# A change to a kernel

A Trainium2 kernel in Tile. Each change is traced through the code before it is run; then its result is given, and at the end why.

## The inputs

From the reference program:

~~~python
D_MODEL = 1024
BATCH = 1
SEQ = 256
DEPTH = 2
HEAD_DIM = 64
A_HEADS = 8
A_WIDTH = A_HEADS * HEAD_DIM
B_WIDTH = 512
C_GROUPS = 4
C_WIDTH = 512
D_HEADS = 8
D_WIDTH = D_HEADS * HEAD_DIM
MOBA_BLOCK = 256
MOBA_TOPK = 3
MOBA_Q_CHUNK = 128
CONV_K = 31
SGU_CHUNK = 128
SB_Q_BLOCK = 128
D_FF = 2816
ROPE_THETA = 10000.0
RMS_EPS = 1e-6
LN_EPS = 1e-5
N_EVEN = (DEPTH + 1) // 2
N_ODD = DEPTH // 2
AB_IN = 3 * A_WIDTH + 2 * B_WIDTH
CD_IN = 2 * C_WIDTH + 3 * D_WIDTH
kernel_name = "hybrid_moba_conv_gmlp_stickbreak_trunk"
_first_inputs = setup_inputs
_narrow_inputs = setup_inputs
_drawn_inputs = setup_inputs
def setup_inputs(seed: int = 0) -> dict:
    key = jax.random.key(seed)
    ks = jax.random.split(key, 17)
    f32 = jnp.float32
    nrm = lambda k, shape, s: jax.random.normal(k, shape, f32) * s
    return {
        'x': jax.random.normal(ks[0], (BATCH, SEQ, D_MODEL), f32),
        'norm_g': 1.0 + nrm(ks[1], (DEPTH, 6, D_MODEL), 0.02),
        'ffn_w_gate': nrm(ks[2], (DEPTH, 2, D_MODEL, D_FF), D_MODEL ** -0.5),
        'ffn_w_up': nrm(ks[3], (DEPTH, 2, D_MODEL, D_FF), D_MODEL ** -0.5),
        'ffn_w_down': nrm(ks[4], (DEPTH, 2, D_FF, D_MODEL), D_FF ** -0.5),
        'ab_w_in': nrm(ks[5], (N_EVEN, D_MODEL, AB_IN), D_MODEL ** -0.5),
        'ab_w_out': nrm(ks[6], (N_EVEN, A_WIDTH + B_WIDTH, D_MODEL), (A_WIDTH + B_WIDTH) ** -0.5),
        'conv_w': nrm(ks[7], (N_EVEN, CONV_K, B_WIDTH), CONV_K ** -0.5),
        'conv_b': nrm(ks[8], (N_EVEN, B_WIDTH), 0.02),
        'conv_ln_g': 1.0 + nrm(ks[9], (N_EVEN, B_WIDTH), 0.02),
        'conv_ln_b': nrm(ks[10], (N_EVEN, B_WIDTH), 0.02),
        'cd_w_in': nrm(ks[11], (N_ODD, D_MODEL, CD_IN), D_MODEL ** -0.5),
        'cd_w_out': nrm(ks[12], (N_ODD, C_WIDTH + D_WIDTH, D_MODEL), (C_WIDTH + D_WIDTH) ** -0.5),
        'sgu_ln_g': 1.0 + nrm(ks[13], (N_ODD, C_WIDTH), 0.02),
        'sgu_ln_b': nrm(ks[14], (N_ODD, C_WIDTH), 0.02),
        'sgu_w': nrm(ks[15], (N_ODD, C_GROUPS, SGU_CHUNK, SGU_CHUNK), SGU_CHUNK ** -0.5),
        'sgu_b': 1.0 + nrm(ks[16], (N_ODD, C_GROUPS, SGU_CHUNK), 0.02),
    }
def setup_inputs(seed=0):
    import zlib
    import numpy as np
    out = dict(_first_inputs(seed))
    spreads = {}
    factors = {}
    for name, (base, spread) in spreads.items():
        noise = np.random.default_rng([zlib.crc32(name.encode()), seed]).standard_normal(out[name].shape)
        drawn = base * np.exp(spread * noise) if base else spread * noise
        out[name] = __import__('jax').numpy.asarray(drawn.astype(out[name].dtype))
    for name, factor in factors.items():
        out[name] = (out[name] * factor).astype(out[name].dtype)
    return out
def setup_inputs(seed=0):
    out = dict(_narrow_inputs(seed))
    wider = {'conv_ln_g': 3.53, 'conv_ln_b': 3.83, 'sgu_ln_g': 12.0, 'sgu_ln_b': 12.0, 'sgu_b': 9.97}
    for name, times in wider.items():
        mean = out[name].mean()
        out[name] = (mean + times * (out[name] - mean)).astype(out[name].dtype)
    return out
def setup_inputs(seed=0):
    import zlib
    import numpy as np
    out = dict(_drawn_inputs(seed))
    spreads = {}
    factors = {}
    for name, (base, spread) in spreads.items():
        noise = np.random.default_rng([zlib.crc32(name.encode()), seed]).standard_normal(out[name].shape)
        drawn = base * np.exp(spread * noise) if base else spread * noise
        out[name] = __import__('jax').numpy.asarray(drawn.astype(out[name].dtype))
    for name, factor in factors.items():
        out[name] = (out[name] * factor).astype(out[name].dtype)
    return out
~~~

## The kernel

This version passes the check below.

~~~python
import math
from contextlib import ExitStack
import numpy as np
import concourse.bass as bass
import concourse.tile as tile
from concourse import mybir
from concourse._compat import with_exitstack
F32 = mybir.dt.float32
F32R = mybir.dt.float32r
BF16 = mybir.dt.bfloat16
AF = mybir.ActivationFunctionType
ALU = mybir.AluOpType
AX = mybir.AxisListType
P = 128
D = 1024
KD = D // P
FF = 2816
FC = 256
NFC = FF // FC
NH = 8
HD = 64
CW = 512
TAPS = 31
PAD = TAPS - 1
NEG = -1e30
PRE_SCALE = 1.0 / 32.0
NW = 12
NRAW = 3
SIDE, EARLY = 13, 5
C_ID, C_ONES, C_MEAN, C_CAUSW, C_ROPE, C_MNEG, C_MSTRICT = 0, 128, 256, 384, 512, 768, 1024
C_KEEP, C_END = 768, 1280
def f32v(ap):
    return ap.bitcast(F32)
@with_exitstack
def trunk(ctx, tc, x, norm_g, w_gate, w_up, w_down, ab_in, ab_out, conv_w, conv_b, conv_g, conv_bb,
          cd_in, cd_out, sgu_g, sgu_b, sgu_w, sgu_bs, consts, out):
    nc = tc.nc
    cp = ctx.enter_context(tc.tile_pool(name="cp", bufs=1))
    wp = ctx.enter_context(tc.tile_pool(name="wp", bufs=1))
    sp = ctx.enter_context(tc.tile_pool(name="sp", bufs=1))
    pp = ctx.enter_context(tc.tile_pool(name="pp", bufs=1, space=bass.MemoryType.PSUM))
    def ps_acc(name, t):
        return pp.tile([P, 512], F32, tag=f"acc{t}", name=name, bufs=2)
    def ps_mm(name):
        return pp.tile([P, 512], F32, tag="mm", name=name, bufs=2)
    def ps_tr(name):
        return pp.tile([P, 512], F32, tag="tr", name=name, bufs=2)
    xs = [cp.tile([P, D], F32, name=f"x{t}") for t in range(2)]
    cst = cp.tile([P, C_KEEP], F32, name="cst")
    ident = cst[:, C_ID:C_ID + P]
    ones = cst[:, C_ONES:C_ONES + P]
    meanw = cst[:, C_MEAN:C_MEAN + P]
    causw = cst[:, C_CAUSW:C_CAUSW + P]
    mhalf = cp.tile([P, 1], F32, name="mhalf")
    nc.gpsimd.memset(mhalf, -0.5)
    early = cp.tile([P, 1], F32, name="early")
    nc.scalar.activation(early, mhalf, AF.Silu)
    def prep(loads, name):
        raw = wp.tile([P, 2048], F32, tag="raw", name=f"raw_{name}", bufs=NRAW)
        for dst, src in loads(raw):
            nc.sync.dma_start(dst, src)
        units = []
        for u in range(2):
            hi = wp.tile([P, 1024], F32R, tag="hi", name=f"hi{u}_{name}", bufs=NW)
            lo = wp.tile([P, 1024], F32R, tag="lo", name=f"lo{u}_{name}", bufs=NW)
            r = raw[:, u * 1024:(u + 1) * 1024]
            nc.scalar.activation(hi, r, AF.Copy)
            nc.vector.tensor_tensor(lo, r, f32v(hi), op=ALU.subtract)
            units.append((hi, lo))
        return units
    def prep_gu(l, j, c):
        units = []
        for half in range(2):
            def loads(raw):
                v = raw.rearrange("p (k g f) -> p k g f", k=4, g=2)
                rows = slice(half * 512, half * 512 + 512)
                cols = slice(c * FC, (c + 1) * FC)
                if (l, j, c, half) == (0, 0, 0, 0):
                    return [(v[:, k:k + 2, g, :], w[l, j, half * 512 + k * P:half * 512 + (k + 2) * P, cols].rearrange("(k p) f -> p k f", p=P))
                            for k in (0, 2) for g, w in ((0, w_gate), (1, w_up))]
                return [(v[:, :, g, :], w[l, j, rows, cols].rearrange("(k p) f -> p k f", p=P))
                        for g, w in ((0, w_gate), (1, w_up))]
            units += prep(loads, f"gu{l}{j}_{c}_{half}")
        return [(hi[:, o:o + 512], lo[:, o:o + 512]) for hi, lo in units for o in (0, 512)]
    def prep_in(w, c, name):
        units = []
        for half in range(2):
            def loads(raw):
                v = raw.rearrange("p (k f) -> p k f", k=4)
                return [(v, w[0, half * 512:half * 512 + 512, c * 512:(c + 1) * 512].rearrange("(k p) f -> p k f", p=P))]
            units += prep(loads, f"{name}_{c}_{half}")
        return [(hi[:, o:o + 512], lo[:, o:o + 512]) for hi, lo in units for o in (0, 512)]
    def prep_rows(w, r0, name):
        def loads(raw):
            v = raw.rearrange("p (k f) -> p k f", k=2)
            return [(v, w[r0:r0 + 256, :].rearrange("(k p) f -> p k f", p=P))]
        return prep(loads, name)
    def mm3(ps, xh, xl, wh, wl, first, last):
        nc.tensor.matmul(ps, xh, wh, start=first, stop=False)
        nc.tensor.matmul(ps, xh, wl, start=False, stop=False)
        nc.tensor.matmul(ps, xl, wh, start=False, stop=last)
    def transposes(src, name, n=4):
        ps = ps_tr(name)
        for i in range(n):
            nc.tensor.transpose(ps[:, i * P:(i + 1) * P], src[:, i * P:(i + 1) * P], ident)
        return ps
    def split(ps, hi, lo):
        nc.scalar.activation(hi, ps, AF.Copy)
        nc.vector.tensor_tensor(lo, ps, f32v(hi), op=ALU.subtract)
    def xT_tiles(t, name):
        hi = sp.tile([P, KD, P], F32R, tag=f"xh{t}", name=f"xh{t}_{name}")
        lo = sp.tile([P, KD, P], F32R, tag=f"xl{t}", name=f"xl{t}_{name}")
        return hi, lo
    def in_turn(dst, src):
        tc.keep_in_program_order(nc.sync.dma_start(dst, src))
    def row_of(row, n):
        return bass.AP(tensor=row.tensor, offset=row.offset, ap=[[0, P], [1, n]])
    def g_row(l, i):
        g = sp.tile([P, D], F32, tag="g", name=f"g{l}_{i}", bufs=2)
        in_turn(g, row_of(norm_g[l, i], D))
        return g
    def rstd_of(s, eps, name):
        v = sp.tile([P, 2], F32, tag="rv", name=f"v_{name}", bufs=4)
        nc.vector.tensor_scalar(v[:, 0:1], s[:, 0:1], s[:, 1:2], eps, op0=ALU.add, op1=ALU.add)
        nc.gpsimd.tensor_tensor(v[:, 1:2], v[:, 0:1], mhalf, op=ALU.pow)
        return v[:, 1:2]
    def pre_norm(t, g, name):
        s = sp.tile([P, 2], F32, tag="rs", name=f"s2_{name}{t}", bufs=4)
        hi, lo = xT_tiles(t, name)
        for j in range(2):
            c = slice(j * 512, (j + 1) * 512)
            y = sp.tile([P, 512], F32, tag="y", name=f"y{j}_{name}{t}", bufs=2)
            nc.vector.tensor_tensor(y, xs[t][:, c], g[:, c], op=ALU.mult)
            ps = transposes(y, f"xT{j}_{name}{t}")
            split(ps, hi[:, 4 * j:4 * j + 4].rearrange("p a b -> p (a b)"), lo[:, 4 * j:4 * j + 4].rearrange("p a b -> p (a b)"))
        for j in range(2):
            c = slice(j * 512, (j + 1) * 512)
            junk = sp.tile([P, 512], F32, tag="y", name=f"j2{j}_{name}{t}", bufs=2)
            nc.scalar.activation(junk, xs[t][:, c], AF.Square, scale=PRE_SCALE, accum_out=s[:, j:j + 1])
        return hi, lo, rstd_of(s, 1e-6, f"p{name}{t}")
    def post_norm(t, acc, g, half, name, last=False):
        sc = PRE_SCALE * (2.0 if half else 1.0)
        eps = 1e-6 * (4.0 if half else 1.0)
        s = sp.tile([P, 2], F32, tag="rs", name=f"s1_{name}{t}", bufs=4)
        tg = sp.tile([P, D], F32, tag="tg", name=f"tg_{name}{t}", bufs=1)
        for j in range(2):
            junk = sp.tile([P, 512], F32, tag="y", name=f"j1{j}_{name}{t}", bufs=2)
            nc.scalar.activation(junk, acc[j], AF.Square, scale=sc, accum_out=s[:, j:j + 1])
        r = rstd_of(s, eps, f"q{name}{t}")
        for j in range(2):
            nc.vector.tensor_tensor(tg[:, j * 512:(j + 1) * 512], acc[j], g[:, j * 512:(j + 1) * 512], op=ALU.mult)
        n = 4 if last else 2
        for j in range(n):
            c = slice(j * D // n, (j + 1) * D // n)
            nc.vector.scalar_tensor_tensor(xs[t][:, c], tg[:, c], r, xs[t][:, c], op0=ALU.mult, op1=ALU.add)
            if last:
                nc.sync.dma_start(out[0, t * P:(t + 1) * P, c], xs[t][:, c])
    def rows_product(t, acc, hi, lo, kts, units, first, last):
        for j in range(2):
            for i, kt in enumerate(kts):
                wh, wl = units[i]
                mm3(acc[j], hi[:, kt, :], lo[:, kt, :], wh[:, j * 512:(j + 1) * 512], wl[:, j * 512:(j + 1) * 512],
                    first and i == 0, last and i == len(kts) - 1)
    def ffn(l, j, pre, tail, hooks=()):
        gu_u, dn_u, hT, acc = {}, {}, {}, {}
        def GU(t, c):
            if c not in gu_u:
                gu_u[c] = prep_gu(l, j, c)
            hi, lo, r = pre[t]
            ps = ps_mm(f"gu{l}{j}_{t}_{c}")
            for k in range(KD):
                wh, wl = gu_u[c][k]
                mm3(ps, hi[:, k, :], lo[:, k, :], wh, wl, k == 0, k == KD - 1)
            sg = sp.tile([P, FC], F32, tag="p", name=f"sg{l}{j}_{t}_{c}", bufs=2)
            nc.scalar.activation(sg, ps[:, 0:FC], AF.Silu, scale=r)
            h = sp.tile([P, FC], F32, tag="pts", name=f"h{l}{j}_{t}_{c}", bufs=2)
            nc.vector.scalar_tensor_tensor(h, ps[:, FC:2 * FC], r, sg, op0=ALU.mult, op1=ALU.mult)
            hT[t, c] = h
        def T(t, c):
            h = hT[t, c]
            ps = transposes(h, f"hT{l}{j}_{t}_{c}", 2)
            d = sp.tile([P, 4, P], F32R, tag=("qT", "kT")[t], name=f"hs{l}{j}_{t}_{c}", bufs=2)
            hi, lo = d[:, 0:2, :], d[:, 2:4, :]
            split(ps[:, 0:FC], hi.rearrange("p a b -> p (a b)"), lo.rearrange("p a b -> p (a b)"))
            hT[t, c] = (hi, lo)
        def Dn(t, c):
            if c not in dn_u:
                dn_u[c] = prep_rows(w_down[l, j], c * FC, f"dn{l}{j}_{c}")
            if c == 0:
                acc[t] = [ps_acc(f"f{l}{j}_{t}_{i}", t) for i in range(2)]
            hi, lo = hT[t, c]
            rows_product(t, acc[t], hi, lo, (0, 1), dn_u[c], c == 0, c == NFC - 1)
            if c == NFC - 1:
                tail(t, acc[t])
        seq = [(GU, 0, 0)]
        for c in range(NFC):
            if c + 1 < NFC:
                seq.append((GU, 0, c + 1))
            seq.append((T, 0, c))
            if c > 0:
                seq.append((T, 1, c - 1))
            if c + 1 == NFC:
                seq.append((Dn, 0, c))
                seq.append((GU, 1, c))
                seq.append((Dn, 1, c - 1))
                seq.append((T, 1, c))
                seq.append((Dn, 1, c))
            else:
                seq.append((GU, 1, c))
                seq.append((Dn, 0, c))
                if c > 0:
                    seq.append((Dn, 1, c - 1))
        hooks = dict(hooks)
        for i, (f, t, c) in enumerate(seq):
            if i in hooks:
                hooks[i]()
            f(t, c)
    def in_proj(t, c, units, pre, name):
        hi, lo, _ = pre[t]
        ps = ps_mm(f"{name}_{t}_{c}")
        for k in range(KD):
            mm3(ps, hi[:, k, :], lo[:, k, :], units[k][0], units[k][1], k == 0, k == KD - 1)
        return ps
    def tok(name, bufs=4):
        return sp.tile([P, 512], F32, tag="tok", name=name, bufs=bufs)
    turns = [(0, 0), (0, 1), (1, 0), (1, 1)] + [(t, ci) for ci in (2, 3, 4) for t in range(2)]
    def even_mixer(pre, tail):
        nm = "ab"
        units, oT = {}, {}
        order = [4, 3, 0, 1, 2]
        sg, qT, kT, va = {}, {}, {}, {}
        hpad = sp.tile([P, 4, PAD + 256], F32, tag="hpad", name="hpad")
        nc.gpsimd.memset(hpad[:, :, 256:256 + PAD], 0.0)
        cacc = sp.tile([P, 4, 256], F32, tag="cacc", name="cacc")
        cs = {}
        def rope_tables(t):
            cs[t] = sp.tile([P, P], F32, tag="cs", name=f"cs{t}", bufs=2)
            nc.vector.tensor_scalar(cs[t], cst[:, C_ROPE + t * P:C_ROPE + (t + 1) * P], pre[t][2], None, op0=ALU.mult)
        def rope(t, ps, name):
            v = ps.rearrange("p (h d) -> p h d", d=HD)
            t1 = tok(f"t1_{name}{t}")
            t2 = tok(f"t2_{name}{t}")
            t1v = t1.rearrange("p (h d) -> p h d", d=HD)
            t2v = t2.rearrange("p (h d) -> p h d", d=HD)
            c = cs[t][:, None, 0:HD].to_broadcast([P, NH, HD])
            s0 = cs[t][:, None, HD:HD + 32].to_broadcast([P, NH, 32])
            s1 = cs[t][:, None, HD + 32:2 * HD].to_broadcast([P, NH, 32])
            nc.vector.tensor_tensor(t1v, v, c, op=ALU.mult)
            nc.vector.tensor_tensor(t2v[:, :, 0:32], v[:, :, 32:64], s0, op=ALU.mult)
            nc.vector.tensor_tensor(t2v[:, :, 32:64], v[:, :, 0:32], s1, op=ALU.mult)
            nc.vector.tensor_tensor(t1, t1, t2, op=ALU.add)
            pt = transposes(t1, f"rT_{name}{t}")
            d = sp.tile([P, 4, P], F32, tag=name, name=f"{name}{t}", bufs=2)
            nc.scalar.activation(d.rearrange("p a b -> p (a b)"), pt, AF.Copy, scale=0.125 if name == "qT" else 1.0)
            return d
        def attention(t):
            oh, ol = xT_tiles(t, "oT")
            oT[t] = (oh, ol)
            nk = t + 1
            hb = 4 // nk
            w = nk * P
            po = ps_acc(f"po{t}", 0)
            nc.tensor.matmul(po, idb, zb, start=True, stop=False, skip_group_check=True)
            for b in range(NH // hb):
                s = ps_mm(f"s{t}_{b}")
                sv = s.rearrange("p (h k) -> p h k", k=w)
                mk = mneg[:, P - t * P:2 * P].rearrange("p (o k) -> p o k", o=1).to_broadcast([P, hb, w])
                nc.tensor.matmul(sv, idb, mk, start=True, stop=False, skip_group_check=True)
                heads = [2 * (b * hb % 4 + i) + b * hb // 4 for i in range(hb)]
                for i, h in enumerate(heads):
                    r = slice((h % 2) * HD, (h % 2) * HD + HD)
                    for a in range(nk):
                        nc.tensor.matmul(sv[:, i, a * P:(a + 1) * P], qT[t][r, h // 2, :], kT[a][r, h // 2, :],
                                         start=False, stop=True, skip_group_check=True)
                mx = sp.tile([P, 12], F32, tag="mx", name=f"mx{t}_{b}", bufs=3)
                nc.vector.tensor_reduce(mx[:, 0:hb], sv, axis=AX.X, op=ALU.max, negate=True)
                p = sp.tile([P, 512], F32, tag="p", name=f"p{t}_{b}", bufs=2)
                pv = p.rearrange("p (h k) -> p h k", k=w)
                for i in range(hb):
                    nc.scalar.activation(pv[:, i, :], sv[:, i, :], AF.Exp, bias=mx[:, i:i + 1], accum_out=mx[:, 4 + i:5 + i])
                nc.vector.reciprocal(mx[:, 8:8 + hb], mx[:, 4:4 + hb])
                nc.vector.tensor_tensor(pv, pv, mx[:, 8:8 + hb, None].to_broadcast([P, hb, w]), op=ALU.mult)
                pt = transposes(p, f"pT{t}_{b}")
                pts = sp.tile([P, 512], F32, tag="pts", name=f"pts{t}_{b}", bufs=2)
                nc.scalar.activation(pts, pt, AF.Copy)
                for i, h in enumerate(heads):
                    for a in range(nk):
                        nc.tensor.matmul(po[(h % 2) * HD:(h % 2) * HD + HD, (h // 2) * P:(h // 2 + 1) * P], va[a][:, h * HD:(h + 1) * HD],
                                         pts[:, (i * nk + a) * P:(i * nk + a + 1) * P], start=False, stop=(a == nk - 1), skip_group_check=True)
            split(po, oh[:, 0:4].rearrange("p a b -> p (a b)"), ol[:, 0:4].rearrange("p a b -> p (a b)"))
        side = sp.tile([P, 4, 256], F32, tag="tg", name="cside", bufs=1)
        def side_taps(taps, lo, hi):
            for j in taps:
                for i in range(2):
                    c = slice(2 * i, 2 * i + 2)
                    total = side[:, c, lo:hi]
                    y = total if j == 0 else sp.tile([P, 2, 256], F32, tag="y", name=f"cy{j}_{i}_{lo}", bufs=2)[:, :, 0:hi - lo]
                    nc.gpsimd.tensor_tensor(y, hpad[:, c, PAD - j + lo:PAD - j + hi], cwT[:, c, j:j + 1].to_broadcast([P, 2, hi - lo]), op=ALU.mult)
                    if j > 0:
                        nc.gpsimd.tensor_tensor(total, total, y, op=ALU.add)
        def conv():
            side_taps(range(EARLY), 0, P)
            side_taps(range(EARLY, SIDE), 0, 2 * P)
            pc = [ps_acc(f"conv{i}", 1) for i in range(2)]
            for j in range(SIDE, TAPS):
                for i in range(4):
                    src = hpad[:, i, PAD - j:PAD - j + 256]
                    acc = pc[i // 2][:, (i % 2) * 256:(i % 2) * 256 + 256]
                    if j == SIDE:
                        nc.vector.tensor_scalar(acc, src, cwT[:, i, j:j + 1], cvec[:, i:i + 1], op0=ALU.mult, op1=ALU.add)
                    else:
                        nc.vector.scalar_tensor_tensor(acc, src, cwT[:, i, j:j + 1], acc, op0=ALU.mult, op1=ALU.add)
            for i in range(2):
                c = slice(2 * i, 2 * i + 2)
                nc.vector.tensor_tensor(cacc[:, c, :], pc[i].rearrange("p (a b) -> p a b", a=2), side[:, c, :], op=ALU.add)
        def conv_norm():
            pm = ps_tr("cmean")
            for i in range(4):
                nc.tensor.matmul(pm[:, 0:256], meanw, cacc[:, i, :], start=(i == 0), stop=(i == 3))
            nc.vector.tensor_tensor(cacc, cacc, pm[:, None, 0:256].to_broadcast([P, 4, 256]), op=ALU.subtract)
            sq = sp.tile([P, 4, 256], F32, tag="tg", name="csq", bufs=1)
            nc.scalar.activation(sq, cacc, AF.Square)
            pvr = ps_tr("cvar")
            for t in range(2):
                for i in range(4):
                    nc.tensor.matmul(pvr[:, 64 * t:64 * t + 1], sq[:, i, (1 - t) * P:(2 - t) * P], meanw[:, 0:1], start=(i == 0), stop=(i == 3))
            pb = ps_tr("crstd")
            for t in range(2):
                v = sp.tile([P, 2], F32, tag="rv", name=f"cv{t}", bufs=4)
                nc.vector.tensor_scalar(v[:, 0:1], pvr[:, 64 * t:64 * t + 1], 1e-5, None, op0=ALU.add)
                nc.gpsimd.tensor_tensor(v[:, 1:2], v[:, 0:1], mhalf, op=ALU.pow)
                dg = sp.tile([P, P], F32, tag="dg", name=f"dg{t}", bufs=2)
                nc.vector.tensor_scalar(dg, ident, v[:, 1:2], None, op0=ALU.mult)
                nc.tensor.matmul(pb[:, (1 - t) * P:(2 - t) * P], ones, dg, start=True, stop=True)
            nc.vector.tensor_tensor(cacc, cacc, pb[:, None, 0:256].to_broadcast([P, 4, 256]), op=ALU.mult)
            for i in range(4):
                nc.scalar.activation(cacc[:, i, :], cacc[:, i, :], AF.Silu, bias=cvec[:, 8 + i:9 + i], scale=cvec[:, 4 + i:5 + i])
            for t in range(2):
                oh, ol = oT[t]
                src = cacc[:, :, (1 - t) * P:(2 - t) * P]
                nc.scalar.activation(oh[:, 4:8, :], src, AF.Copy)
                nc.vector.tensor_tensor(ol[:, 4:8, :], src, f32v(oh[:, 4:8, :]), op=ALU.subtract)
        def evac(t, ci, ps):
            if ci == 0:
                sg[t] = tok(f"sg{t}")
                nc.scalar.activation(sg[t], ps, AF.Sigmoid, scale=pre[t][2])
            elif ci == 1:
                h = tok(f"hc{t}")
                nc.vector.scalar_tensor_tensor(h, ps, pre[t][2], sg[t], op0=ALU.mult, op1=ALU.mult)
                pt = transposes(h, f"hcT{t}")
                nc.scalar.activation(hpad[:, :, (1 - t) * P:(2 - t) * P], pt.rearrange("p (a b) -> p a b", b=P), AF.Copy)
            elif ci == 2:
                rope_tables(t)
                qT[t] = rope(t, ps, "qT")
            elif ci == 3:
                kT[t] = rope(t, ps, "kT")
            else:
                va[t] = sp.tile([P, 512], F32, tag="va", name=f"va{t}", bufs=2)
                nc.scalar.activation(va[t], ps, AF.Copy, scale=pre[t][2])
        ow = []
        def proj(t, ci):
            if ci not in units:
                units[ci] = prep_in(ab_in, order[ci], nm)
            evac(t, ci, in_proj(t, ci, units[ci], pre, nm))
        def out_proj(t):
            if not ow:
                ow.extend(prep_rows(ab_out[0], 256 * i, f"abo{i}") for i in range(4))
            acc = [ps_acc(f"m0_{t}_{i}", t) for i in range(2)]
            for i in range(4):
                rows_product(t, acc, oT[t][0], oT[t][1], (2 * i, 2 * i + 1), ow[i], i == 0, i == 3)
            tail(t, acc)
        for t, ci in turns:
            proj(t, ci)
            if (t, ci) == (1, 0):
                side_taps(range(EARLY), P, 2 * P)
            if ci == 4:
                attention(t)
        conv()
        conv_norm()
        for t in range(2):
            out_proj(t)
    def odd_mixer(pre, tail):
        nm = "cd"
        units, oT = {}, {}
        order = [2, 3, 4, 1, 0]
        qT, kT, vs = {}, {}, {}
        gb = sp.tile([P, 2, 512], F32, tag="hpad", name="sgu_gb")
        lng, lnb = gb[:, 0, :], gb[:, 1, :]
        for dst, src in ((lng, sgu_g), (lnb, sgu_b)):
            row = src[0]
            in_turn(dst, row_of(row, 512))
        both = sp.tile([P, 2, 512], F32, tag="cacc", name="vl")
        vl = [both[:, t, :] for t in range(2)]
        def oT_of(t):
            if t not in oT:
                oT[t] = xT_tiles(t, "oT2")
            return oT[t]
        def headsT(t, ps, sc, name):
            s = tok(f"tk_{name}{t}")
            nc.scalar.activation(s, ps, AF.Copy, scale=sc)
            pt = transposes(s, f"sT_{name}{t}")
            d = sp.tile([P, 4, P], F32, tag=name, name=f"s{name}{t}", bufs=2)
            nc.vector.tensor_copy(d.rearrange("p a b -> p (a b)"), pt)
            return d
        def stick(t):
            oh, ol = oT_of(t)
            po = ps_acc(f"so{t}", 0)
            nc.tensor.matmul(po, idb, zb, start=True, stop=False, skip_group_check=True)
            nk = t + 1
            w = nk * P
            hb = 4 // nk
            for b in range(NH // hb):
                heads = [2 * (b * hb % 4 + i) + b * hb // 4 for i in range(hb)]
                z = ps_mm(f"z{t}_{b}")
                zv = z.rearrange("p (h k) -> p h k", k=w)
                nc.tensor.matmul(zv, idb, mstrict[:, None, 0:w].to_broadcast([P, hb, w]), start=True, stop=False, skip_group_check=True)
                for i, h in enumerate(heads):
                    r = slice((h % 2) * HD, (h % 2) * HD + HD)
                    for a in range(nk):
                        nc.tensor.matmul(zv[:, i, a * P:(a + 1) * P], qT[t][r, h // 2, :], kT[t - a][r, h // 2, :],
                                         start=False, stop=True, skip_group_check=True)
                G = sp.tile([P, 512], F32, tag="p", name=f"G{t}_{b}", bufs=2)
                nc.scalar.activation(G, z, AF.Sigmoid, scale=-1.0)
                A = tok(f"A{t}_{b}")
                nc.scalar.activation(A, z, AF.Sigmoid)
                C = sp.tile([P, 512], F32, tag="pts", name=f"C{t}_{b}", bufs=2)
                for i in range(hb):
                    c = slice(i * w, (i + 1) * w)
                    nc.vector.tensor_tensor_scan(C[:, c], G[:, c], ones[:, 0:1].to_broadcast([P, w]), 1.0, ALU.mult, ALU.mult)
                Av = A.rearrange("p (h k) -> p h k", k=w)
                Cv = C.rearrange("p (h k) -> p h k", k=w)
                nc.vector.tensor_tensor(Av[:, :, 1:w], Av[:, :, 1:w], Cv[:, :, 0:w - 1], op=ALU.mult)
                pt = transposes(A, f"aT{t}_{b}")
                AT = tok(f"AT{t}_{b}")
                nc.scalar.activation(AT, pt, AF.Copy)
                for i, h in enumerate(heads):
                    for a in range(nk):
                        nc.tensor.matmul(po[(h % 2) * HD:(h % 2) * HD + HD, (h // 2) * P:(h // 2 + 1) * P], vs[t - a][:, h * HD:(h + 1) * HD],
                                         AT[:, (i * nk + a) * P:(i * nk + a + 1) * P], start=False, stop=(a == nk - 1), skip_group_check=True)
            split(po, oh[:, 4:8].rearrange("p a b -> p (a b)"), ol[:, 4:8].rearrange("p a b -> p (a b)"))
        def evac(t, ci, ps):
            r = pre[t][2]
            if ci == 0:
                r8 = sp.tile([P, 1], F32, tag="r8", name=f"r8_{t}", bufs=2)
                nc.vector.tensor_scalar(r8, r, 0.125, None, op0=ALU.mult)
                qT[t] = headsT(t, ps, r8, "qT")
            elif ci == 1:
                kT[t] = headsT(t, ps, r, "kT")
            elif ci == 2:
                vs[t] = sp.tile([P, 512], F32, tag="va", name=f"sv{t}", bufs=2)
                nc.scalar.activation(vs[t], ps, AF.Copy, scale=r)
            elif ci == 3:
                v = tok(f"gv{t}")
                nc.scalar.activation(v, ps, AF.Gelu_apprx_tanh, scale=r)
                st = sp.tile([P, 8], F32, tag="bn", name=f"bn{t}", bufs=2)
                nc.vector.bn_stats(st[:, 0:6], v)
                mv = sp.tile([P, 4], F32, tag="mv", name=f"mv{t}", bufs=2)
                nc.vector.bn_aggr(mv[:, 0:2], st[:, 0:6])
                nc.vector.tensor_scalar(mv[:, 2:3], mv[:, 1:2], 1e-5, None, op0=ALU.add)
                nc.gpsimd.tensor_tensor(mv[:, 3:4], mv[:, 2:3], mhalf, op=ALU.pow)
                nc.vector.tensor_scalar(v, v, mv[:, 0:1], mv[:, 3:4], op0=ALU.subtract, op1=ALU.mult)
                nc.vector.tensor_tensor(v, v, lng, op=ALU.mult)
                nc.vector.tensor_tensor(vl[t], v, lnb, op=ALU.add)
            else:
                u = tok(f"gu{t}")
                nc.scalar.activation(u, ps, AF.Gelu_apprx_tanh, scale=r)
                pm = ps_acc(f"mix{t}", 0)
                for g in range(4):
                    nc.tensor.matmul(pm[:, g * P:(g + 1) * P], swT[:, g, :], vl[t][:, g * P:(g + 1) * P], start=True, stop=True)
                for g in range(4):
                    c = slice(g * P, (g + 1) * P)
                    nc.vector.scalar_tensor_tensor(u[:, c], pm[:, c], sbT[:, g:g + 1], u[:, c], op0=ALU.add, op1=ALU.mult)
                oh, ol = oT_of(t)
                pt = transposes(u, f"ocT{t}")
                split(pt, oh[:, 0:4].rearrange("p a b -> p (a b)"), ol[:, 0:4].rearrange("p a b -> p (a b)"))
        ow = []
        def proj(t, ci):
            if ci not in units:
                units[ci] = prep_in(cd_in, order[ci], nm)
            evac(t, ci, in_proj(t, ci, units[ci], pre, nm))
        def out_proj(t):
            if not ow:
                ow.extend(prep_rows(cd_out[0], 256 * i, f"cdo{i}") for i in range(4))
            acc = [ps_acc(f"m1_{t}_{i}", t) for i in range(2)]
            for i in range(4):
                rows_product(t, acc, oT[t][0], oT[t][1], (2 * i, 2 * i + 1), ow[i], i == 0, i == 3)
            tail(t, acc)
        for t, ci in turns:
            proj(t, ci)
        for t in range(2):
            stick(t)
        for t in range(2):
            out_proj(t)
    nc.scalar.dma_start(cst[:, 0:P], consts[:, 0:P])
    g0 = sp.tile([P, D], F32, tag="g", name="g0_0", bufs=2)
    for j in range(2):
        c = slice(j * 512, (j + 1) * 512)
        nc.sync.dma_start(xs[0][:, c], x[0, 0:P, c])
        nc.scalar.dma_start(g0[:, c], row_of(norm_g[0, 0, c], 512))
    pre = {0: pre_norm(0, g0, "l0f0")}
    def second_tile():
        nc.sync.dma_start(xs[1], x[0, P:2 * P, :])
        pre[1] = pre_norm(1, g0, "l0f0")
    idb = cp.tile([P, P], BF16, name="idb")
    nc.vector.tensor_copy(idb, ident)
    zb = cp.tile([P, 512], BF16, name="zb")
    nc.vector.memset(zb, 0.0)
    mneg = cp.tile([P, 2 * P], BF16, name="mneg")
    mstrict = cp.tile([P, 2 * P], BF16, name="mstrict")
    cwT = cp.tile([P, 4, TAPS], F32, name="cwT")
    cvec = cp.tile([P, 12], F32, name="cvec")
    swT = cp.tile([P, 4, P], F32, name="swT")
    sbT = cp.tile([P, 4], F32, name="sbT")
    small = {}
    def small_loads():
        in_turn(cst[:, P:C_KEEP], consts[:, P:C_KEEP])
        masks = sp.tile([P, 512], F32, tag="tok", name="masks", bufs=4)
        in_turn(masks[:, 0:C_END - C_KEEP], consts[:, C_KEEP:C_END])
        nc.gpsimd.tensor_copy(mneg, masks[:, 0:2 * P])
        nc.gpsimd.tensor_copy(mstrict, masks[:, 2 * P:4 * P])
        small["cw"] = sp.tile([P, 512], F32, tag="tok", name="cw_sb", bufs=4)
        in_turn(small["cw"][0:TAPS, :], conv_w[0])
        small["cv"] = sp.tile([12, P], F32, tag="dg", name="cv_sb", bufs=2)
        for i, vv in enumerate((conv_b, conv_g, conv_bb)):
            in_turn(small["cv"][4 * i:4 * i + 4], vv[0].rearrange("(a b) -> a b", b=P))
        small["sw"] = sp.tile([P, 4, P], F32, tag="tok", name="sw_sb", bufs=4)
        in_turn(small["sw"], sgu_w[0].rearrange("g t s -> t g s"))
        small["sb"] = sp.tile([4, P], F32, tag="dg", name="sbt_sb", bufs=2)
        in_turn(small["sb"], sgu_bs[0])
    def small_weights():
        cw_sb, cv_sb, sw_sb, sbt_sb = (small[k] for k in ("cw", "cv", "sw", "sb"))
        pt = ps_tr("cwT_ps")
        for i in range(4):
            nc.tensor.transpose(pt[:, i * 32:i * 32 + TAPS], cw_sb[0:TAPS, i * P:(i + 1) * P], ident[0:TAPS, 0:TAPS])
        nc.tensor.transpose(pt[:, P:P + 12], cv_sb, ident[0:12, 0:12])
        nc.vector.tensor_copy(cwT, pt[:, 0:P].rearrange("p (i j) -> p i j", j=32)[:, :, 0:TAPS])
        nc.vector.tensor_copy(cvec, pt[:, P:P + 12])
        pt = ps_tr("swT_ps")
        for g in range(4):
            nc.tensor.transpose(pt[:, g * P:(g + 1) * P], sw_sb[:, g, :], ident)
        nc.vector.tensor_tensor(swT, pt.rearrange("p (g t) -> p g t", t=P), causw[:, None, :].to_broadcast([P, 4, P]), op=ALU.mult)
        pt = ps_tr("sbT_ps")
        nc.tensor.transpose(pt[:, 0:4], sbt_sb, ident[0:4, 0:4])
        nc.vector.tensor_copy(sbT, pt[:, 0:4])
    state = {"pre": pre}
    def tail_of(l, i_post, half, nxt, name):
        gp = {}
        def tail(t, acc):
            if not gp:
                gp["post"] = g_row(l, i_post)
                if nxt is not None:
                    gp["pre"] = g_row(*nxt)
            post_norm(t, acc, gp["post"], half, name, last=nxt is None)
            if nxt is not None:
                state.setdefault("next", {})[t] = pre_norm(t, gp["pre"], name)
        return tail
    def step(run, *args):
        run(*args)
        state["pre"] = state.pop("next", None)
    for l in range(2):
        step(ffn, l, 0, state["pre"], tail_of(l, 1, True, (l, 2), f"l{l}m"), ((1, second_tile), (6, small_loads)) if l == 0 else ())
        if l == 0:
            small_weights()
        step(even_mixer if l == 0 else odd_mixer, state["pre"], tail_of(l, 3, False, (l, 4), f"l{l}f1"))
        step(ffn, l, 1, state["pre"], tail_of(l, 5, True, (1, 0) if l == 0 else None, f"l{l + 1}f0"))
def constants():
    c = np.zeros((P, C_END), np.float32)
    i = np.arange(P)
    c[:, C_ID:C_ID + P] = np.eye(P)
    c[:, C_ONES:C_ONES + P] = 1.0
    c[:, C_MEAN:C_MEAN + P] = 1.0 / CW
    c[:, C_CAUSW:C_CAUSW + P] = i[:, None] >= i[None, :]
    c[:, C_MNEG + P:C_MNEG + 2 * P] = np.where(i[None, :] >= i[:, None], 0.0, NEG)
    c[:, C_MSTRICT:C_MSTRICT + P] = np.where(i[None, :] > i[:, None], 0.0, NEG)
    inv = np.float32(10000.0) ** (-np.arange(0, HD, 2, dtype=np.float32) / np.float32(HD))
    for t in range(2):
        ang = (t * P + P - 1 - i).astype(np.float32)[:, None] * inv[None, :].astype(np.float32)
        cos, sin = np.cos(ang), np.sin(ang)
        c[:, C_ROPE + t * P:C_ROPE + (t + 1) * P] = np.concatenate([cos, cos, -sin, sin], axis=1)
    return c
_INS = ['x', 'norm_g', 'ffn_w_gate', 'ffn_w_up', 'ffn_w_down', 'ab_w_in', 'ab_w_out', 'conv_w', 'conv_b', 'conv_ln_g', 'conv_ln_b',
        'cd_w_in', 'cd_w_out', 'sgu_ln_g', 'sgu_ln_b', 'sgu_w', 'sgu_b']
TURNED = {'x': (1,), 'sgu_w': (2, 3), 'sgu_b': (2,)}
def turned(a, axes):
    for ax in axes:
        s = a.shape
        a = np.flip(a.reshape(s[:ax] + (s[ax] // P, P) + s[ax + 1:]), ax + 1).reshape(s)
    return a
def kernel(**inputs):
    import concourse.bacc as _bacc
    from concourse.bass_utils import run_bass_kernel_spmd as _run
    nc = _bacc.Bacc("TRN2", target_bir_lowering=False, num_devices=1)
    arrays, args = {}, []
    for name in _INS + ['consts']:
        a = constants() if name == 'consts' else np.asarray(inputs[name])
        if name in TURNED:
            a = turned(a, TURNED[name])
        a = np.ascontiguousarray(a)
        arrays[f"in_{name}_dram"] = a
        args.append(nc.dram_tensor(f"in_{name}_dram", a.shape, mybir.dt.from_np(a.dtype), kind="ExternalInput").ap())
    args.append(nc.dram_tensor("out_0_dram", (1, 256, D), F32, kind="ExternalOutput").ap())
    with tile.TileContext(nc) as tc:
        trunk(tc, *args)
    r = _run(nc, [arrays], core_ids=[0])
    return np.ascontiguousarray(turned(r.results[0]["out_0_dram"], (1,)))
~~~

## The check

Each version is built for the chip and then run in the instruction-level simulator with its race detector on. The run must end, and the outputs must be finite and agree with the reference within bounds. A version can fail by a data race, a semaphore race, a deadlock, NaN or inf, wrong values, a read of memory that it has not written, or a refusal by the build. The simulator fills memory that was never written with NaN and refuses most reads of bytes that still belong to an earlier tile. Tile gives a tile its slot at its first write; tiles of one tag take their slots in the order in which the code first writes them, while other ready work may be reordered; a deadlock over slots is found when the kernel is built.

## Change 1, to the kernel above

~~~diff
--- before.py
+++ after.py
@@ -68,6 +68,8 @@
             nc.vector.tensor_tensor(lo, r, f32v(hi), op=ALU.subtract)
             units.append((hi, lo))
         return units
+    def halves(t):
+        return [(xs[t][:, o:o + 512], x[0, t * P:(t + 1) * P, o:o + 512]) for o in (0, 512)]
     def prep_gu(l, j, c):
         units = []
         for half in range(2):
@@ -75,9 +77,10 @@
                 v = raw.rearrange("p (k g f) -> p k g f", k=4, g=2)
                 rows = slice(half * 512, half * 512 + 512)
                 cols = slice(c * FC, (c + 1) * FC)
-                if (l, j, c, half) == (0, 0, 0, 0):
-                    return [(v[:, k:k + 2, g, :], w[l, j, half * 512 + k * P:half * 512 + (k + 2) * P, cols].rearrange("(k p) f -> p k f", p=P))
-                            for k in (0, 2) for g, w in ((0, w_gate), (1, w_up))]
+                if (l, j, c) == (0, 0, 0):
+                    pairs = [(v[:, k:k + 2, g, :], w[l, j, half * 512 + k * P:half * 512 + (k + 2) * P, cols].rearrange("(k p) f -> p k f", p=P))
+                             for k in (0, 2) for g, w in ((0, w_gate), (1, w_up))]
+                    return pairs[:2] + halves(1) + pairs[2:] if half == 0 else pairs
                 return [(v[:, :, g, :], w[l, j, rows, cols].rearrange("(k p) f -> p k f", p=P))
                         for g, w in ((0, w_gate), (1, w_up))]
             units += prep(loads, f"gu{l}{j}_{c}_{half}")
@@ -116,7 +119,7 @@
     def row_of(row, n):
         return bass.AP(tensor=row.tensor, offset=row.offset, ap=[[0, P], [1, n]])
     def g_row(l, i):
-        g = sp.tile([P, D], F32, tag="g", name=f"g{l}_{i}", bufs=2)
+        g = sp.tile([P, D], F32, tag="g", name=f"g{l}_{i}", bufs=1)
         in_turn(g, row_of(norm_g[l, i], D))
         return g
     def rstd_of(s, eps, name):
@@ -124,15 +127,15 @@
         nc.vector.tensor_scalar(v[:, 0:1], s[:, 0:1], s[:, 1:2], eps, op0=ALU.add, op1=ALU.add)
         nc.gpsimd.tensor_tensor(v[:, 1:2], v[:, 0:1], mhalf, op=ALU.pow)
         return v[:, 1:2]
-    def pre_norm(t, g, name):
+    def pre_norm(t, gi, name):
         s = sp.tile([P, 2], F32, tag="rs", name=f"s2_{name}{t}", bufs=4)
         hi, lo = xT_tiles(t, name)
         for j in range(2):
-            c = slice(j * 512, (j + 1) * 512)
+            ps = transposes(xs[t][:, j * 512:(j + 1) * 512], f"xT{j}_{name}{t}")
             y = sp.tile([P, 512], F32, tag="y", name=f"y{j}_{name}{t}", bufs=2)
-            nc.vector.tensor_tensor(y, xs[t][:, c], g[:, c], op=ALU.mult)
-            ps = transposes(y, f"xT{j}_{name}{t}")
-            split(ps, hi[:, 4 * j:4 * j + 4].rearrange("p a b -> p (a b)"), lo[:, 4 * j:4 * j + 4].rearrange("p a b -> p (a b)"))
+            gk = gT[:, gi * KD + 4 * j:gi * KD + 4 * j + 4, None].to_broadcast([P, 4, P])
+            nc.vector.tensor_tensor(y.rearrange("p (a b) -> p a b", b=P), ps.rearrange("p (a b) -> p a b", b=P), gk, op=ALU.mult)
+            split(y, hi[:, 4 * j:4 * j + 4].rearrange("p a b -> p (a b)"), lo[:, 4 * j:4 * j + 4].rearrange("p a b -> p (a b)"))
         for j in range(2):
             c = slice(j * 512, (j + 1) * 512)
             junk = sp.tile([P, 512], F32, tag="y", name=f"j2{j}_{name}{t}", bufs=2)
@@ -163,6 +166,17 @@
                     first and i == 0, last and i == len(kts) - 1)
     def ffn(l, j, pre, tail, hooks=()):
         gu_u, dn_u, hT, acc = {}, {}, {}, {}
+        def both(_, c):
+            gu_u[c] = prep_gu(l, j, c)
+            if 1 not in pre:
+                pre[1] = pre_norm(1, 0, "l0f0")
+            ps = [ps_mm(f"gu{l}{j}_{t}_{c}") for t in range(2)]
+            for u in range(0, KD, 2):
+                for t in range(2):
+                    for k in (u, u + 1):
+                        mm3(ps[t], pre[t][0][:, k, :], pre[t][1][:, k, :], *gu_u[c][k], k == 0, k == KD - 1)
+            for t in range(2):
+                gated(t, c, ps[t])
         def GU(t, c):
             if c not in gu_u:
                 gu_u[c] = prep_gu(l, j, c)
@@ -171,6 +185,9 @@
             for k in range(KD):
                 wh, wl = gu_u[c][k]
                 mm3(ps, hi[:, k, :], lo[:, k, :], wh, wl, k == 0, k == KD - 1)
+            gated(t, c, ps)
+        def gated(t, c, ps):
+            r = pre[t][2]
             sg = sp.tile([P, FC], F32, tag="p", name=f"sg{l}{j}_{t}_{c}", bufs=2)
             nc.scalar.activation(sg, ps[:, 0:FC], AF.Silu, scale=r)
             h = sp.tile([P, FC], F32, tag="pts", name=f"h{l}{j}_{t}_{c}", bufs=2)
@@ -192,7 +209,8 @@
             rows_product(t, acc[t], hi, lo, (0, 1), dn_u[c], c == 0, c == NFC - 1)
             if c == NFC - 1:
                 tail(t, acc[t])
-        seq = [(GU, 0, 0)]
+        first = (l, j) == (0, 0)
+        seq = [(both, 0, 0) if first else (GU, 0, 0)]
         for c in range(NFC):
             if c + 1 < NFC:
                 seq.append((GU, 0, c + 1))
@@ -206,7 +224,8 @@
                 seq.append((T, 1, c))
                 seq.append((Dn, 1, c))
             else:
-                seq.append((GU, 1, c))
+                if c > 0 or not first:
+                    seq.append((GU, 1, c))
                 seq.append((Dn, 0, c))
                 if c > 0:
                     seq.append((Dn, 1, c - 1))
@@ -491,20 +510,27 @@
             stick(t)
         for t in range(2):
             out_proj(t)
+    zb = cp.tile([P, 512], BF16, name="zb")
+    nc.vector.memset(zb, 0.0)
+    warm = ps_tr("warm")
+    for i in range(8):
+        nc.tensor.matmul(warm, zb[:, 0:P], zb, start=True, stop=True)
     nc.scalar.dma_start(cst[:, 0:P], consts[:, 0:P])
-    g0 = sp.tile([P, D], F32, tag="g", name="g0_0", bufs=2)
-    for j in range(2):
-        c = slice(j * 512, (j + 1) * 512)
-        nc.sync.dma_start(xs[0][:, c], x[0, 0:P, c])
-        nc.scalar.dma_start(g0[:, c], row_of(norm_g[0, 0, c], 512))
-    pre = {0: pre_norm(0, g0, "l0f0")}
-    def second_tile():
-        nc.sync.dma_start(xs[1], x[0, P:2 * P, :])
-        pre[1] = pre_norm(1, g0, "l0f0")
+    gT = cp.tile([P, 6 * KD], F32, name="gT")
+    gt_sb = sp.tile([6 * KD, P], F32, tag="gt", name="gt_sb", bufs=1)
+    def g_rows(n):
+        return gt_sb[n * KD:(n + 1) * KD], norm_g[n // 3, 2 * (n % 3)].rearrange("(k p) -> k p", p=P)
+    def g_columns(n0, n1):
+        pt = ps_tr(f"gT{n0}")
+        nc.tensor.transpose(pt[:, 0:KD * n1], gt_sb[0:KD * n1], ident[0:KD * n1, 0:KD * n1])
+        nc.vector.tensor_copy(gT[:, KD * n0:KD * n1], pt[:, KD * n0:KD * n1])
+    nc.scalar.dma_start(*g_rows(0))
+    for dst, src in halves(0):
+        nc.sync.dma_start(dst, src)
+    g_columns(0, 1)
+    pre = {0: pre_norm(0, 0, "l0f0")}
     idb = cp.tile([P, P], BF16, name="idb")
     nc.vector.tensor_copy(idb, ident)
-    zb = cp.tile([P, 512], BF16, name="zb")
-    nc.vector.memset(zb, 0.0)
     mneg = cp.tile([P, 2 * P], BF16, name="mneg")
     mstrict = cp.tile([P, 2 * P], BF16, name="mstrict")
     cwT = cp.tile([P, 4, TAPS], F32, name="cwT")
@@ -513,6 +539,8 @@
     sbT = cp.tile([P, 4], F32, name="sbT")
     small = {}
     def small_loads():
+        for n in range(1, 6):
+            in_turn(*g_rows(n))
         in_turn(cst[:, P:C_KEEP], consts[:, P:C_KEEP])
         masks = sp.tile([P, 512], F32, tag="tok", name="masks", bufs=4)
         in_turn(masks[:, 0:C_END - C_KEEP], consts[:, C_KEEP:C_END])
@@ -529,6 +557,7 @@
         in_turn(small["sb"], sgu_bs[0])
     def small_weights():
         cw_sb, cv_sb, sw_sb, sbt_sb = (small[k] for k in ("cw", "cv", "sw", "sb"))
+        g_columns(1, 6)
         pt = ps_tr("cwT_ps")
         for i in range(4):
             nc.tensor.transpose(pt[:, i * 32:i * 32 + TAPS], cw_sb[0:TAPS, i * P:(i + 1) * P], ident[0:TAPS, 0:TAPS])
@@ -548,17 +577,15 @@
         def tail(t, acc):
             if not gp:
                 gp["post"] = g_row(l, i_post)
-                if nxt is not None:
-                    gp["pre"] = g_row(*nxt)
             post_norm(t, acc, gp["post"], half, name, last=nxt is None)
             if nxt is not None:
-                state.setdefault("next", {})[t] = pre_norm(t, gp["pre"], name)
+                state.setdefault("next", {})[t] = pre_norm(t, 3 * nxt[0] + nxt[1] // 2, name)
         return tail
     def step(run, *args):
         run(*args)
         state["pre"] = state.pop("next", None)
     for l in range(2):
-        step(ffn, l, 0, state["pre"], tail_of(l, 1, True, (l, 2), f"l{l}m"), ((1, second_tile), (6, small_loads)) if l == 0 else ())
+        step(ffn, l, 0, state["pre"], tail_of(l, 1, True, (l, 2), f"l{l}m"), ((5, small_loads),) if l == 0 else ())
         if l == 0:
             small_weights()
         step(even_mixer if l == 0 else odd_mixer, state["pre"], tail_of(l, 3, False, (l, 4), f"l{l}f1"))
~~~

### Trace

1. Hunks, in order.
- `halves(t)`: two DMA pairs for `xs[t]`, columns 0:512 and 512:1024.
- `prep_gu`: chunk (0,0,0) uses four DMAs per half. Half 0 inserts `halves(1)` after its first two.
- `g_row`: tag "g" goes from `bufs=2` to `bufs=1`.
- `pre_norm(t, gi, name)`: transposes raw `xs[t]` into tag "tr", then multiplies by `gT` columns `gi*8+4j .. +4` into "y", then splits from "y".
- `ffn`: `both` runs both token tiles of chunk 0 in two "mm" banks, and `gated` is factored out of `GU`. `seq` starts with `both` and drops `(GU, 1, 0)` when `first`.
- Prologue: `zb` moves up, and eight `warm` matmuls go into a "tr" bank. `gT` [128, 48] and `gt_sb` [48, 128] are new. `g_columns(0, 1)` runs, and `second_tile` goes.
- `small_loads`: five more row loads. `small_weights`: `g_columns(1, 6)`.
- `tail_of`: the `pre` row is dropped and a column index is passed. The hook becomes `(5, small_loads)`.

2. Are the gain rows indexed correctly? `norm_g[n // 3, 2 * (n % 3)]` gives n=0:(0,0), 1:(0,2), 2:(0,4), 3:(1,0), 4:(1,2), 5:(1,4). The tail's `3 * nxt[0] + nxt[1] // 2` gives (0,2)→1, (0,4)→2, (1,0)→3, (1,2)→4, (1,4)→5. The two maps agree. Each row is 8×128, and transposing it puts feature 128k+p at partition p, column 8n+k. That is the layout `ps` has after transposing x, so scaling after the transpose is the same arithmetic.

3. Prologue operands. `zb` is set by `nc.vector.memset(zb, 0.0)` before `warm` reads it. Each warm output is 128×512 fp32, 2048 bytes, which is one bank. Every one has `start=True`, and nothing reads the result. The next users of "tr" are transposes on the same engine, and the Trainium skill's TensorE page says matmuls start and complete in program order. `g_columns(0, 1)` reads `gt_sb[0:8]`, loaded by `nc.scalar.dma_start(*g_rows(0))`, and `ident[0:8, 0:8]`, loaded by the preceding DMA. It writes `gT[:, 0:8]`. Tile tracks both dependencies. The shapes [8,128]→[128,8] fit.

4. `pre_norm(0, 0, ...)` reads `gT[:, 0:4]` and then `gT[:, 4:8]`, both written in step 3. The multiply has one PSUM tensor input, `ps`, and one SBUF input, `gk`, which VectorE may take. `split` then reads SBUF `y`, legal for ScalarE and VectorE.

5. `both`: is `xs[1]` loaded before its use? `gu_u[c] = prep_gu(l, j, c)` comes first and emits `pairs[:2] + halves(1) + pairs[2:]`, writing `xs[1]` in full. `pre[1] = pre_norm(1, 0, "l0f0")` follows, reading columns 0:8 again. The two `ps_mm` tiles occupy the tag's two slots. For u=0,2,4,6 and both t, k covers 0..7, with `start` at 0 and `stop` at 7. The groups interleave but lie in different banks, so neither clears the other's written bits.

6. Slots after `both`. "pts" holds h(0,0) and h(1,0). `GU(0, 1)` needs a third slot, released by T(0,0), which stands later in the code. T(0,0) reads only h(0,0), the identity, a "tr" bank and its own "qT" tile, so it does not need h(0,1). Ready work may go ahead of the blocked write, so no cycle forms. At `GU(0, 2)`, h(1,0) and h(0,1) are live, and T(0,1) frees one without h(0,2). "mm" slots are freed by `gated`. Weight units: 4 for chunk 0, 4 for chunk 1 and 2 for down 0 make 10, within `NW = 12`.

7. Tag "g" with one slot: each tail calls `g_row` once, and its readers are the two `post_norm` calls. The next tail's load waits for those reads, which do not depend on that load. SBUF falls by 4096 bytes in "g" and grows by 192 for `gT` and 512 for the "gt" slot, a net saving.

8. Hook position: seq is 0 both, 1 GU(0,1), 2 T(0,0), 3 Dn(0,0), 4 GU(0,2), 5 T(0,1). `small_loads` therefore writes `gt_sb[8:48]` during the first FFN. This fills the row-form staging tile and does not touch `gT`.

9. Who writes `gT[:, 8:48]`, and when? The sole writer is `nc.vector.tensor_copy(gT[:, KD * n0:KD * n1], ...)` in `g_columns(1, 6)`, called from `small_weights`. The driver reads:
`step(ffn, l, 0, state["pre"], tail_of(l, 1, True, (l, 2), ...), ...)`
`if l == 0: small_weights()`
So `small_weights` is traced only after the whole first `ffn` has been traced.

10. What does that `ffn` read? `Dn` at c == NFC-1 = 10 calls `tail(t, acc[t])`. With nxt = (0, 2) the tail calls `pre_norm(0, 1, "l0m")`. There gi=1, so j=0 reads `gT[:, 8:12]` and j=1 reads `gT[:, 12:16]`. Only columns 0:8 have been written by then. The pair for t=1 reads the same columns. All of these reads precede `g_columns(1, 6)` in code order.

11. Could scheduling bring the copy forward? Dependencies follow trace order, so the later copy into columns 8:48 is a write after those reads and must wait for them. `gT` is one `cp` tile with one slot, so no other initialised version exists. The old code loaded its row inside the tail with `gp["pre"] = g_row(*nxt)`, and that line is removed.

12. Remaining uses: indices 2 to 5 are all read after `small_weights`, so they have a writer. Only index 1 is early. Its bytes hold the simulator's NaN fill, which would spread through `y`, the projections and the output if the read were let through.

13. Weighing: slots, banks, new operands and PSUM groups hold up to the first tail. There, `pre_norm(t, 1, ...)` reads `gT[:, 8:16]` before any write, on every schedule. The forecast is failure by a read of never-written memory, with NaN as its consequence rather than a separate cause.

Verdict before the run: it reads memory that it has not written, or goes out of bounds (chance of passing: 2 in 100).

### Result

The version read memory that it had not written, or went out of bounds.

~~~text
RuntimeError: Attempt to read data for sbuf tensor gT_86 (id: 12) accessed memory that's uninitialized
~~~

## Trying a fix

Steps 9 and 10 found this fault. The message's `gT_86` is the `gT` tile, and its uninitialized bytes are columns 8:16, read with `gi` = 1 by the first tail. The repair tried here traces `g_columns(1, 6)` after `small_loads` and before that tail.

~~~diff
--- before.py
+++ after.py
@@ -558,5 +558,4 @@
     def small_weights():
         cw_sb, cv_sb, sw_sb, sbt_sb = (small[k] for k in ("cw", "cv", "sw", "sb"))
-        g_columns(1, 6)
         pt = ps_tr("cwT_ps")
         for i in range(4):
@@ -586,5 +585,5 @@
         state["pre"] = state.pop("next", None)
     for l in range(2):
-        step(ffn, l, 0, state["pre"], tail_of(l, 1, True, (l, 2), f"l{l}m"), ((5, small_loads),) if l == 0 else ())
+        step(ffn, l, 0, state["pre"], tail_of(l, 1, True, (l, 2), f"l{l}m"), ((5, small_loads), (20, lambda: g_columns(1, 6))) if l == 0 else ())
         if l == 0:
             small_weights()
~~~

Position 20 is `Dn(0, 3)`; the row loads stand at 5 and the first tail at 60, so `gT[:, 8:48]` is written before its reads. The transpose takes one "tr" slot and frees it after the copy, needing no later work, and no tile is added. What remains is a fault of the interleaved first chunk or the single "g" slot that the early stop hid, which seems unlikely. Chance of passing: 88 in 100.

The patched version passed the check.

The pass confirms that `gT[:, 8:48]` is now written before the first tail reads it, and that no second fault stood behind the first on the simulator; the patched version was not run on a chip. The patch cures the fault and gives up no part of the change. Calling `g_columns(1, 6)` at the end of `small_loads` is another place the code offers, which no run tested.

## Why change 1 failed

The deciding rule is definition before use in program order, which follows from the code and the message: a read takes its dependency only from writes traced before it. Before the change, `gp["pre"] = g_row(*nxt)` loaded each pre-norm gain row but the first inside the tail that used it, and the prologue loaded the first before its use, so the write always came first. A chip would be harmed too: nothing in the code fills those columns first, so the activations would be scaled by leftover bytes.

The trace in hindsight. Steps 9 to 11 decided it, and they hold: the sole writer of columns 8:48, the reads in the first tail, and a dependency order that bars the later copy from coming forward. Recounting gives 2816/256 = 11 chunks, so the last is c = 10; hook 5 falls before `T(0, 1)`; units are 4 + 4 + 2 = 10; `gT` takes 192 bytes and "gt" 512 against 4096 saved. The doubts about the "pts" slots, the single "g" slot and the interleaved "mm" groups are settled for the simulator by the patched version, which keeps all three.

To carry over. When a value loaded inside its consumer is replaced by a shared table filled in parts, list for each column range the call that writes it and the first call that reads it, including callbacks such as a tail that runs inside an earlier stage than the fill.
